# A change to a kernel

A Trainium2 kernel in raw Bass. Each change is traced through the code before it is run; then its result is given, and at the end why.

## The inputs

From the reference program:

~~~python
D_MODEL = 1024
BATCH = 1
SEQ = 512
DEPTH = 1
GRID_W = 64
CTX_LEN = 256
N_DIR = 2
N_MOD = 6
NORM_EPS = 1e-6
RWKV_HEAD = 64
RWKV_HEADS = 8
D_RWKV = RWKV_HEADS * RWKV_HEAD
LORA_W = 64
LORA_A = 64
LORA_G = 128
RWKV_COLS = 3 * D_RWKV + LORA_W + LORA_A + LORA_G
GN_EPS = 64e-5
MLSTM_HEADS = 4
MLSTM_DQK = 64
MLSTM_DV = 128
D_MLSTM_QK = MLSTM_HEADS * MLSTM_DQK
D_MLSTM = MLSTM_HEADS * MLSTM_DV
MLSTM_CHUNK = 64
IN_SIZES = (RWKV_COLS, 2 * D_MLSTM_QK, D_MLSTM, N_DIR * MLSTM_HEADS, N_DIR * MLSTM_HEADS, D_MLSTM, D_MODEL, D_MODEL)
IN_COLS = RWKV_COLS + 2 * D_MLSTM_QK + 2 * D_MLSTM + 2 * N_DIR * MLSTM_HEADS + 2 * D_MODEL
PEER_HEADS = 8
N_KEYS = 128
N_EXPERTS = N_KEYS * N_KEYS
PEER_TOPK = 16
PEER_QDIM = 256
KEY_DIM = PEER_QDIM // 2
PEER_BLOCK = 128
kernel_name = "hybrid_rwkv7_mlstm_peer_dit_layer"
~~~

The reference program's inputs, by name, type and shape:

~~~text
x: float32 [1, 512, 1024]
c: float32 [1, 1024]
ctx: float32 [1, 256, 1024]
c_ctx: float32 [1024]
ada_w: float32 [1, 1024, 6144]
ada_b: float32 [1, 6144]
norm1_g: float32 [1, 1024]
w_in: float32 [1, 1024, 5392]
rwkv_conv: float32 [1, 3, 1792]
rwkv_w0: float32 [1, 2, 512]
rwkv_w_up: float32 [1, 2, 64, 512]
rwkv_a0: float32 [1, 2, 512]
rwkv_a_up: float32 [1, 2, 64, 512]
rwkv_g_up: float32 [1, 128, 512]
rwkv_k_k: float32 [1, 512]
rwkv_k_a: float32 [1, 512]
rwkv_r_k: float32 [1, 512]
rwkv_ln_w: float32 [1, 512]
rwkv_ln_b: float32 [1, 512]
mlstm_conv: float32 [1, 3, 512]
mlstm_i_b: float32 [1, 2, 4]
mlstm_f_b: float32 [1, 2, 4]
mlstm_norm_g: float32 [1, 512]
w_branch_a: float32 [1, 512, 1024]
w_branch_b: float32 [1, 512, 1024]
w_out: float32 [1, 1024, 1024]
norm2_g: float32 [1, 1024]
peer_wq: float32 [1, 1024, 2048]
peer_keys: float32 [1, 8, 2, 128, 128]
peer_u: float32 [1, 16384, 1024]
peer_v: float32 [1, 16384, 1024]
final_g: float32 [1024]
~~~

## The kernel

This version passes the check below. Parts that the changes do not touch are left out, as marked.

~~~python
from contextlib import ExitStack
import numpy as np
import concourse.bass as bass
from concourse import mybir
F32 = mybir.dt.float32
F32R = mybir.dt.float32r
U32 = mybir.dt.uint32
ALU = mybir.AluOpType
ACT = mybir.ActivationFunctionType
AX = mybir.AxisListType
P = 128
D = 1024
# ... lines 13 to 22 left out
C = 64
# ... lines 24 to 27 left out
MC = 128
# ... lines 29 to 31 left out
class Count:
    def __init__(self, eng, sem):
        self.eng, self.sem, self.n = eng, sem, 0
    def __call__(self, ins):
        ins.then_inc(self.sem, 1)
        self.n += 1
        self.eng.wait_ge(self.sem, self.n)
class Steps:
    def __init__(self, sem, names):
        self.sem, self.names = sem, list(names)
    def start(self, eng):
        eng.sem_inc(self.sem, 1)
    def wait(self, eng, i, name):
        eng.wait_ge(self.sem, i * len(self.names) + (self.names.index(name) + 2))
    def wait_last(self, eng, i):
        eng.wait_ge(self.sem, i * len(self.names) + 1)
    def mark(self, ins):
        ins.then_inc(self.sem, 1)
def product(pe, out, wh, wl, xh, xl, first, last):
    pe.matmul(out, wh, xh, start=first, stop=False)
# ... lines 52 to 72 left out
class Modulation:
# ... lines 74 to 100 left out
    def turn(self, pe):
# ... lines 102 to 115 left out
def phase_modulation(nc, a, b, h_dram):
    with ExitStack() as ctx:
        sb = alloc(nc, ctx)
        def sem(name):
            return b.semaphore(nc, name)
# ... lines 121 to 149 left out
        def _(act):
# ... lines 151 to 160 left out
            for j in range(KT):
                act.wait_ge(scaled, 2 * j + 2)
                for s, (lo, hi) in enumerate(((0, TX), (TX, TX + TC))):
# ... lines 164 to 173 left out
        def _(pe):
# ... lines 175 to 183 left out
            mod.turn(pe)
        @block.vector
        def _(v):
# ... lines 187 to 192 left out
            link(v.reciprocal(rs[:], rs[:]))
# ... lines 194 to 197 left out
            for k in range(KT):
                for s, (src, lo, hi) in enumerate(((xx, 0, TX), (xc, TX, TX + TC))):
                    v.scalar_tensor_tensor(out=h[:, k, lo:hi], in0=src[:, k, :], scalar=scale[:, s, k:k + 1],
                                           in1=rs[:, lo:hi], op0=ALU.mult, op1=ALU.mult).then_inc(scaled, 1)
def phase_projection(nc, a, b):
    with ExitStack() as ctx:
        sb = alloc(nc, ctx)
        def sem(name):
            return b.semaphore(nc, name)
# ... lines 207 to 257 left out
        def _(act):
            act.wait_ge(small_in, 32)
            for k in range(2):
                act.sem_inc(taps[k], 1)
# ... lines 262 to 266 left out
            with act.Fori(0, n_r) as i:
                for k in range(2):
                    act.wait_ge(mm_done[k], i + 1)
                    t = i * 2 + k
                    act.activation(b.fX[:, bass.ds(t, 1), :], ps_x[k][:].unsqueeze(1), ACT.Copy,
                                   scale=cw[:, bass.ds(t, 1), 1]).then_inc(centre[k], 1)
                    act.activation(b.fC[:, bass.ds(t, 1), :], ps_c[k][:, 0:TC].unsqueeze(1), ACT.Copy,
                                   scale=cw[:, bass.ds(t, 1), 1]).then_inc(centre[k], 1)
# ... lines 275 to 286 left out
        def _(v):
            with v.Fori(0, n_r) as i:
                for k in range(2):
# ... lines 290 to 292 left out
                    o = b.fX[:, bass.ds(t, 1), :].rearrange("p o (r w) -> p (o r) w", w=GRID_W)
                    zc, oc = ps_c[k][:, 0:TC], b.fC[:, bass.ds(t, 1), :].rearrange("p o w -> p (o w)")
                    v.scalar_tensor_tensor(out=o[:, :, 1:], in0=z[:, :, :-1], scalar=cw[:, bass.ds(t, 1), 0],
                                           in1=o[:, :, 1:], op0=ALU.mult, op1=ALU.add)
                    v.scalar_tensor_tensor(out=oc[:, 1:], in0=zc[:, :-1], scalar=cw[:, bass.ds(t, 1), 0],
                                           in1=oc[:, 1:], op0=ALU.mult, op1=ALU.add).then_inc(one, 1)
                    v.wait_ge(one, i * 2 + k + 1)
                    v.scalar_tensor_tensor(out=o[:, :, :-1], in0=z[:, :, 1:], scalar=cw[:, bass.ds(t, 1), 2],
                                           in1=o[:, :, :-1], op0=ALU.mult, op1=ALU.add)
                    v.scalar_tensor_tensor(out=oc[:, :-1], in0=zc[:, 1:], scalar=cw[:, bass.ds(t, 1), 2],
# ... lines 303 to 319 left out
def phase_values(nc, a, b):
    with ExitStack() as ctx:
        sb = alloc(nc, ctx)
        def sem(name):
            return b.semaphore(nc, name)
# ... lines 325 to 369 left out
        def _(v):
            v.memset(b.vM[:, :, :, DV:], 1.0).then_inc(ones_col, 1)
            link = Count(v, dve)
            for s, (z, n) in enumerate(((b.qX, TX), (b.qC, TC))):
# ... lines 374 to 383 left out
def rwkv_masks():
    r = np.arange(C)
    out = np.zeros((C, 2, N_MASKS, C), np.float32)
    for z in range(2):
        first = (lambda s, t: s < t) if z == 0 else (lambda s, t: s > t)
        s_t = first(r[:, None], r[None, :])
# ... lines 390 to 397 left out
        for n, size in enumerate(LEVELS):
            out[:, z, M_OFF + n] = off(size) & t_s
    return np.concatenate([out, out], 0)
def phase_rwkv_features(nc, a, b, f, T, tag):
    nch = T // C
    with ExitStack() as ctx:
        sb = alloc(nc, ctx)
        def sem(name):
            return b.semaphore(nc, name + tag)
# ... lines 407 to 411 left out
        first = sb("w65_first" + tag, [P, nch, C + 1])
# ... lines 413 to 427 left out
        def _(act):
# ... lines 429 to 431 left out
            act.activation(tmp[:], b.kk[:, :, 0:T], ACT.Square).then_inc(sq_done, 1)
            for z in range(2):
                for c in range(PAIRS):
# ... lines 435 to 444 left out
                    act.activation(b.qa[:, z, c, 0:T], ps[2 * (n % 2) + 1][:, 0:T], ACT.Tanh,
# ... lines 446 to 465 left out
        def _(v):
# ... lines 467 to 471 left out
            for c in range(PAIRS):
                m = v.tensor_scalar(b.kk[:, c, 0:T], f[:, 4 + c, :], vecs[:, 4, c:c + 1], None, ALU.mult)
            m.then_inc(sq_in, 1)
            link(v.memset(first[:], 0.0))
            link(v.memset(first[:, :, 0:1], 1.0))
            for z in range(2):
# ... lines 478 to 482 left out
                for c in range(PAIRS):
                    v.wait_ge(dec_done, z * PAIRS + c + 1)
                    w = w65[:, c].rearrange("p n t -> p (n t)")
                    g = b.G[:, z, c, 0:nch * (C + 1)]
                    if z:
                        w, g = w[:, ::-1], g[:, ::-1]
                    v.tensor_tensor_scan(out=g, data0=w, data1=first[:].rearrange("p n t -> p (n t)"), initial=0.0,
# ... lines 490 to 496 left out
            link(v.reciprocal(tmp[:], tmp[:]))
            link(v.tensor_tensor(b.kk[:, :, 0:T], b.kk[:, :, 0:T], tmp[:], ALU.mult))
            for z in range(2):
                v.wait_ge(a_done, (z + 1) * PAIRS)
                qa, ke = b.qa[:, z, :, 0:T], b.ke[:, z, :, 0:T]
                link(v.tensor_scalar(qa, qa, 0.5, 0.5, ALU.mult, ALU.add))
                for c in range(PAIRS):
                    m = v.tensor_scalar(ke[:, c], qa[:, c], vecs[:, 5, c:c + 1], one_ka[:, c:c + 1], ALU.mult, ALU.add)
                link(m)
                link(v.tensor_tensor(ke, ke, f[:, 4:8, :], ALU.mult))
                link(v.tensor_tensor(qa, qa, b.kk[:, :, 0:T], ALU.mult))
def phase_rwkv_scan(nc, a, b, f, T, tag, need_out):
    nch = T // C
    with ExitStack() as ctx:
        sb = alloc(nc, ctx)
        def sem(name):
            return b.semaphore(nc, name + tag)
        def each(name, shape):
            return [sb(f"{name}{g}" + tag, shape) for g in range(2)]
        RW = 3 * C
        pr, ginv = each("pr", [P, PAIRS, RW]), each("ginv", [P, PAIRS, C])
        diagonal = {n: each(n, [P, PAIRS, P]) for n in ("pd", "qs", "ks", "vs", "lt", "mt", "qt", "kt", "ti", "td", "xd")}
        pd, qs, ks, vs, lt, mt, qt, kt, ti, td, xd = diagonal.values()
        at, bt, vv, ro = (each(n, [P, PAIRS, C]) for n in ("at", "bt", "vv", "ro"))
        rr, uu, st, tm = (each(n, [P, PAIRS, C]) for n in ("rr", "uu", "st", "tm"))
        psw = [[ctx.enter_context(nc.psum_tensor(f"ps_rs{g}{k}" + tag, [P, 2, 512], F32)) for k in range(2)]
               for g in range(2)]
        pe_names = ["Q", "K", "T", "V"] + [x + str(s) for s in LEVELS for x in ("X", "Y", "YT")
                                           if x + str(s) != f"Y{LEVELS[-1]}"] + ["R", "U"] + ["O"] * need_out + ["S"]
        prep_names = ["gi", "p", "q", "k"] + ["rho"] * need_out
        copy_names = ["vs", "pd"] + ["ro"] * need_out
        dve_names = (["tt_m", "td"] + ["bt"] * need_out + ["mt"]
                     + ["at"] * need_out + [x + str(s) for s in LEVELS for x in ("x", "ti", "td")
                                          if x + str(s) != f"ti{LEVELS[-1]}"] + ["s1", "s2"])
        act_names = ["lt", "qt", "kt", "ti", "v", "r", "u"] + ["out"] * need_out
        pe_s = [Steps(sem(f"rws_pe{g}"), pe_names) for g in range(2)]
        dve_s = [Steps(sem(f"rws_dve{g}"), dve_names) for g in range(2)]
        act_s = [Steps(sem(f"rws_act{g}"), act_names) for g in range(2)]
        prep_s = [Steps(sem(f"rws_prep{g}"), prep_names) for g in range(2)]
        copy_s = [Steps(sem(f"rws_copy{g}"), copy_names) for g in range(2)]
        unit, state_in = sem("rws_unit"), sem("rws_state")
        zeroed = sem("rws_zeroed")
        turn = sem("rws_turn")
        block = ctx.enter_context(nc.Block())
        def start_of(i, g, stride, base=0):
            return i * stride + base if g == 0 else i * (-stride) + ((nch - 1) * stride + base)
        def mask(g, m, shape):
            ap = b.masks[:, g, m, :]
            for _ in shape[1:-1]:
                ap = ap.unsqueeze(1)
            return ap.to_broadcast(shape)
        def wide(g, k, lo):
            return psw[g][k][:, :, 0:2 * RW].rearrange("p b (m x) -> p b m x", x=RW)[:, :, :, lo:lo + C]
        def quad(t):
            return t[:].rearrange("p (b m) x -> p b m x", b=2)
        def blocks(t):
            for h in range(2):
                part = slice(h * C, (h + 1) * C)
                yield part, t[part, :, part]
        def both_blocks(eng_op, t):
            for part, block_ in blocks(t):
                m = eng_op(part, block_)
            return m
        def flat(t):
            return t[:].rearrange("p m x -> p (m x)")
        def quad_part(ap):
            return ap.rearrange("p (b m) x -> p b m x", b=2)
        def in_chunks(eng, body):
            with eng.Fori(0, nch - 1) as i:
                body(i, True)
            body(nch - 1, False)
        @block.gpsimd
        def _(g_):
            for pair in diagonal.values():
                for t in pair:
                    g_.memset(t[:], 0.0).then_inc(zeroed, 1)
        @block.scalar
        def _(act):
            act.wait_ge(zeroed, 2 * len(diagonal))
            for g in range(2):
                act_s[g].start(act)
                act.activation(pr[g][:, :, 2 * C:], b.unit[:].unsqueeze(1).to_broadcast([P, PAIRS, C]),
                               ACT.Copy).then_inc(unit, 1)
            def values(n, g):
                copy_s[g].mark(both_blocks(lambda part, o: act.activation(
                    o, f[part, 8:12, bass.ds(start_of(n, g, C), C)], ACT.Copy), vs[g]))
            def keys(n, g):
                prep_s[g].wait(act, n, "rho" if need_out else "p")
                copy_s[g].mark(both_blocks(lambda part, o: act.activation(o, pr[g][part, :, 0:C], ACT.Copy), pd[g]))
                if need_out:
                    copy_s[g].mark(act.activation(ro[g][:], pr[g][:, :, C:2 * C], ACT.Copy))
            for g in range(2):
                copy_s[g].start(act)
                values(0, g)
                keys(0, g)
            def body(i, more):
                for g in range(2):
                    pe_s[g].wait(act, i, "Q")
                    dve_s[g].wait(act, i, "bt" if need_out else "tt_m")
                    act_s[g].mark(both_blocks(lambda part, o: act.activation(
                        quad_part(o), wide(g, 0, 0)[part], ACT.Copy), lt[g]))
                    act_s[g].mark(both_blocks(lambda part, o: act.activation(
                        quad_part(o), wide(g, 0, 2 * C)[part], ACT.Copy, scale=-1.0), qt[g]))
                for g in range(2):
                    pe_s[g].wait(act, i, "K")
                    dve_s[g].wait(act, i, "at" if need_out else "mt")
                    act_s[g].mark(both_blocks(lambda part, o: act.activation(
                        quad_part(o), wide(g, 1, 2 * C)[part], ACT.Copy), kt[g]))
                for g in range(2):
                    pe_s[g].wait(act, i, "T")
                    act_s[g].mark(act.activation(flat(ti[g]), psw[g][0][:, 0, :], ACT.Copy))
                    pe_s[g].wait(act, i, "V")
                    act_s[g].mark(act.activation(vv[g][:], psw[g][0][:, 1, 0:PAIRS * C].rearrange(
                        "p (m x) -> p m x", m=PAIRS), ACT.Copy))
                if more:
                    for g in range(2):
                        values(i + 1, g)
                for g in range(2):
                    pe_s[g].wait(act, i, "R")
                    act_s[g].mark(act.activation(rr[g][:], psw[g][0][:, 0, 0:PAIRS * C].rearrange(
                        "p (m x) -> p m x", m=PAIRS), ACT.Copy))
                for g in range(2):
                    pe_s[g].wait(act, i, "U")
                    act_s[g].mark(act.activation(uu[g][:], psw[g][1][:, 1, 0:PAIRS * C].rearrange(
                        "p (m x) -> p m x", m=PAIRS), ACT.Copy))
                if need_out:
                    for g in range(2):
                        pe_s[g].wait(act, i, "O")
                        act_s[g].mark(act.activation(b.rwo[:, g, :, bass.ds(start_of(i, g, C), C)],
                                                     psw[g][0][:, 0, 0:PAIRS * C].rearrange("p (m x) -> p m x", m=PAIRS),
                                                     ACT.Copy))
                if more:
                    for g in range(2):
                        keys(i + 1, g)
            in_chunks(act, body)
        @block.tensor
        def _(pe):
            for g in range(2):
                pe_s[g].start(pe)
# ... lines 636 to 638 left out
            def body(i, more):
                for k, (name, step, buf) in enumerate((("Q", "q", qs), ("K", "k", ks))):
                    for g in range(2):
                        if k == 0:
                            prep_s[g].wait(pe, i, prep_names[-1])
                            dve_s[g].wait_last(pe, i)
                            act_s[g].wait_last(pe, i)
                        pe.sem_inc(turn, 1)
                        for m in range(PAIRS):
                            mm = pe.matmul(psw[g][k][:, m // 2, (m % 2) * RW:(m % 2 + 1) * RW],
                                           buf[g][:, m, :], pr[g][:, m, :], start=True, stop=True)
                        pe_s[g].mark(mm)
                for g in range(2):
                    dve_s[g].wait(pe, i, "bt" if need_out else "td")
                    act_s[g].wait(pe, i, "qt")
                    copy_s[g].wait(pe, i, "vs")
                    pe.sem_inc(turn, 1)
# ... lines 656 to 658 left out
                    pe_s[g].mark(mm)
# ... lines 660 to 662 left out
                    pe_s[g].mark(mm)
                for n, s in enumerate(LEVELS):
                    for g in range(2):
# ... lines 666 to 669 left out
                        pe.sem_inc(turn, 1)
# ... lines 671 to 673 left out
                        pe_s[g].mark(mm)
                    for g in range(2):
# ... lines 676 to 678 left out
                        pe.sem_inc(turn, 1)
                        if s != LEVELS[-1]:
# ... lines 681 to 683 left out
                            pe_s[g].mark(mm)
# ... lines 685 to 687 left out
                        pe_s[g].mark(mm)
                for g in range(2):
                    act_s[g].wait(pe, i, "v")
                    copy_s[g].wait(pe, i, copy_names[-1])
                    pe.sem_inc(turn, 1)
# ... lines 693 to 696 left out
                    pe_s[g].mark(mm)
                for g in range(2):
                    dve_s[g].wait(pe, i, f"td{LEVELS[-1]}")
                    act_s[g].wait(pe, i, "r")
                    pe.sem_inc(turn, 1)
# ... lines 702 to 704 left out
                    pe_s[g].mark(mm)
                for g in range(2):
                    act_s[g].wait(pe, i, "u")
                    pe.sem_inc(turn, 1)
                    if need_out:
# ... lines 710 to 714 left out
                        pe_s[g].mark(mm)
                    for m in range(PAIRS):
                        o = psw[g][1][:, 1, m * C:(m + 1) * C]
                        pe.matmul(o, kt[g][:, m, :], vv[g][:, m, :], start=True, stop=False)
                        mm = pe.matmul(o, qt[g][:, m, :], uu[g][:, m, :], start=False, stop=True)
                    pe_s[g].mark(mm)
            in_chunks(pe, body)
        @block.vector
        def _(v):
            v.wait_ge(zeroed, 2 * len(diagonal))
            for g in range(2):
                dve_s[g].start(v)
                if not need_out:
                    v.memset(pr[g][:, :, C:2 * C], 0.0).then_inc(state_in, 1)
                    v.memset(st[g][:], 0.0).then_inc(state_in, 1)
                else:
                    v.tensor_copy(st[g][:], b.state[:, g]).then_inc(state_in, 1)
            v.wait_ge(state_in, 2 if need_out else 4)
            small = [P, PAIRS, C]
            four = [P, 2, 2, C]
            def prepare(i, g, what):
                t0 = start_of(i, g, C)
                cur = b.G[:, g, :, bass.ds(start_of(i, g, C + 1, 1 - g), C)]
                prev = b.G[:, g, :, bass.ds(start_of(i, g, C + 1, g), C)]
                if what == "gi":
                    m = v.reciprocal(ginv[g][:], cur)
                elif what == "p":
                    m = v.tensor_tensor(pr[g][:, :, 0:C], b.kk[:, :, bass.ds(t0, C)], prev, ALU.mult)
                elif what == "rho":
                    m = v.tensor_tensor(pr[g][:, :, C:2 * C], f[:, 0:4, bass.ds(t0, C)], cur, ALU.mult)
                else:
                    prep_s[g].wait(v, i, "gi")
                    to, src = (qs[g], b.qa) if what == "q" else (ks[g], b.ke)
# ... lines 748 to 754 stand in the diff
                    prepare(0, g, what)
            def body(i, more):
                for g in range(2):
                    dve_s[g].wait_last(v, i)
                for g in range(2):
                    pe_s[g].wait(v, i, "Q")
                    dve_s[g].mark(v.tensor_tensor(quad(tm[g]), wide(g, 0, 0), mask(g, M_NEG1_ST, four), ALU.mult))
                    dve_s[g].wait(v, i, "tt_m")
                    dve_s[g].mark(both_blocks(lambda part, o: v.tensor_tensor(
                        o, tm[g][part], b.unit[part].unsqueeze(1).to_broadcast([C, PAIRS, C]), ALU.add), td[g]))
                    if need_out:
                        dve_s[g].mark(v.tensor_tensor(quad(bt[g]), wide(g, 0, C), mask(g, M_NEG_INCL, four), ALU.mult))
                for g in range(2):
                    pe_s[g].wait(v, i, "K")
                    dve_s[g].mark(both_blocks(lambda part, o: v.tensor_tensor(
                        quad_part(o), wide(g, 1, 0)[part], mask(g, M_STRICT, four)[part], ALU.mult), mt[g]))
                    if need_out:
                        dve_s[g].mark(v.tensor_tensor(quad(at[g]), wide(g, 1, C), mask(g, M_INCL, four), ALU.mult))
                for n, s in enumerate(LEVELS):
                    for g in range(2):
                        pe_s[g].wait(v, i, f"X{s}")
                        dve_s[g].mark(v.tensor_tensor(
                            xd[g][:].rearrange("p m (h x) -> p (m h) x", x=C),
                            psw[g][0][:, 1, :].rearrange("p (m x) -> p m x", x=C), mask(g, M_OFF + n, [P, 2 * PAIRS, C]),
                            ALU.mult))
                    for g in range(2):
                        if s != LEVELS[-1]:
                            pe_s[g].wait(v, i, f"Y{s}")
                            dve_s[g].mark(v.tensor_tensor(flat(ti[g]), flat(ti[g]), psw[g][1][:, 0, :], ALU.subtract))
# ... lines 784 to 790 stand in the diff
                        prepare(i + 1, g, "rho")
                for g in range(2):
                    pe_s[g].wait(v, i, "S")
                    dve_s[g].mark(v.tensor_tensor(tm[g][:], psw[g][1][:, 1, 0:PAIRS * C].rearrange(
                        "p (m x) -> p m x", m=PAIRS), st[g][:], ALU.add))
                    dve_s[g].wait(v, i, "s1")
                    dve_s[g].mark(v.tensor_tensor(
                        st[g][:], tm[g][:],
                        b.G[:, g, :, bass.ds(start_of(i, g, C + 1, C * (1 - g)), 1)].to_broadcast(small), ALU.mult))
            in_chunks(v, body)
            if not need_out:
                for g in range(2):
                    dve_s[g].wait_last(v, nch)
                    v.tensor_copy(b.state[:, g], st[g][:]).then_inc(state_in, 1)
def phase_rwkv_output(nc, a, b):
    f = b.fX
    with ExitStack() as ctx:
        sb = alloc(nc, ctx)
        def sem(name):
            return b.semaphore(nc, name)
# ... lines 811 to 827 left out
        def _(act):
            act.activation(gd[:], f[:, 13, :], ACT.Tanh, scale=0.5).then_inc(tanh_done, 1)
            for n, (z, c) in enumerate(units):
                act.wait_ge(centred, n + 1)
                act.activation(sq[:, z, c], b.rwo[:, z, c], ACT.Square).then_inc(squared, 1)
            for n, (z, c) in enumerate(units):
# ... lines 834 to 836 left out
        def _(pe):
            for n, (z, c) in enumerate(units):
# ... lines 839 to 841 left out
            for n, (z, c) in enumerate(units):
# ... lines 843 to 859 left out
        def _(v):
            link = Count(v, dve)
            for n, (z, c) in enumerate(units):
# ... lines 863 to 865 left out
            link(v.tensor_tensor(bonus[:], b.ke[:, 0], b.ke[:, 1], ALU.add))
# ... lines 867 to 874 left out
            link(v.reciprocal(sq[:], sq[:]))
# ... lines 876 to 895 left out
def phase_mlstm_gates(nc, a, b):
    T = TX + TC
    NCH = T // MC
    with ExitStack() as ctx:
        sb = alloc(nc, ctx)
        def sem(name):
            return b.semaphore(nc, name)
# ... lines 903 to 946 left out
        def _(v):
            link = Count(v, dve)
            for lo, hi, rev in ((0, 32, False), (32, GROWS, True)):
                for dst, src in (((0, TC), (TX, T)), ((TC, T), (0, TX))):
                    s = b.gates[lo:hi, :, src[0]:src[1]]
# ... lines 952 to 979 left out
            for lo, hi in ((0, 32), (32, GROWS)):
                for k in range(5):
                    src = chunks(rows[lo:hi, k])
                    dst = (b.g_rows[lo:hi, k] if k < 3 else b.g_turn[lo:hi, k - 3])
                    m_ = v.tensor_copy(chunks(dst), src[:, :, ::-1] if lo else src)
# ... lines 985 to 990 left out
        def _(pe):
# ... lines 992 to 1001 left out
            mod.turn(pe)
def phase_mlstm(nc, a, b, q, T, v0, n0, tag, need_out):
    nch = T // MC
    with ExitStack() as ctx:
        sb = alloc(nc, ctx)
        def sem(name):
            return b.semaphore(nc, name + tag)
# ... lines 1009 to 1013 left out
        qa = sb("mqa" + tag, [P, 2, MC])
# ... lines 1015 to 1017 left out
        def pipelined(first, second):
            names = []
            for u in range(UNITS + 1):
                if u < UNITS:
                    names += [f"{x}{u}" for x in first]
# ... lines 1023 to 1025 left out
        pool_names = [x for z in range(2) for x in [f"k{z}0", f"k{z}1"] + [f"q{z}"] * need_out + [f"v{z}"]]
        pe_names = pipelined(["S"], ["N"])
        if need_out:
            act_names = pipelined(["kt", "e"], ["ab"])
            dve_names = []
            for u in range(UNITS + 1):
                dve_names += [f"m{u}", f"qa{u}"] * (u < UNITS)
# ... lines 1033 to 1037 left out
        pool_s, pe_s, act_s, dve_s = (Steps(sem(n), names) for n, names in (
            ("mls_pool", pool_names), ("mls_pe", pe_names), ("mls_act", act_names), ("mls_dve", dve_names)))
        zeroed, state_in = sem("mls_zero"), sem("mls_state")
        block = ctx.enter_context(nc.Block())
        units = [(u, u // MH, u % MH) for u in range(UNITS)]
        def start_of(i, z):
            return i * MC if z == 0 else i * (-MC) + (nch - 1) * MC
# ... lines 1045 to 1047 left out
        def _(g):
            pool_s.start(g)
            g.memset(kz[:], 0.0).then_inc(zeroed, 1)
            g.wait_ge(zeroed, 1)
            with g.Fori(0, nch) as i:
                pe_s.wait_last(g, i)
                dve_s.wait_last(g, i)
                for z in range(2):
                    t0 = start_of(i, z)
                    for par in range(2):
                        lo = par * DQK
                        pool_s.mark(g.tensor_copy(kz[lo:lo + DQK, z, par::2, :], q[lo:lo + DQK, 2:4, bass.ds(t0, MC)]))
                        pool_s.wait(g, i, f"k{z}{par}")
                    if need_out:
                        pool_s.mark(g.tensor_copy(qc[:, z], q[:, 0:2, bass.ds(t0, MC)]))
                    pool_s.mark(g.tensor_copy(vc[:, z], b.vM[:, bass.ds(chunk_of(i, z) + v0, 1), :, :].rearrange(
# ... lines 1064 to 1066 left out
        def _(pe):
            pe_s.start(pe)
            with pe.Fori(0, nch) as i:
                for u, z, h in units + [(UNITS, 0, 0)]:
                    k = u % 2
                    if u < UNITS:
# ... lines 1073 to 1076 left out
                        rows = b.g_rows[:, 1 - need_out:(3 if need_out else 2), bass.ds(i * MC + n0 * MC, MC)]
                        if need_out:
                            pe.matmul(ps_s[k][:, 0:MC], kz[:, z, h, :], qc[:, z, h // 2, :], start=True, stop=True)
                        pe.transpose(ps_s[k][:, MC:2 * MC], kz[:, z, h, :], b.ident[:])
                        pe_s.mark(pe.matmul(ps_b[k][:, (0 if need_out else MC):(3 if need_out else 2) * MC],
                                            b.select[:, u, :], rows, start=True, stop=True))
                    if u:
                        w, zw, hw = units[u - 1]
                        k = w % 2
                        if need_out:
                            dve_s.wait(pe, i, f"P{w}")
                            pe.matmul(ps_n[k][:, 0:MC], vc[:, zw, hw, 0:DV], pw[:, k], start=True, stop=False)
                            pe.matmul(ps_n[k][:, 0:MC], b.mC[:, w, 0:DV], qa[:, k], start=False, stop=True)
                            pe.matmul(ps_n[k][:, MC:2 * MC], b.ones[:], pw[:, k], start=True, stop=False)
                            pe.matmul(ps_n[k][:, MC:2 * MC], b.mC[:, w, DV:DV + 1].to_broadcast([P, P]), qa[:, k],
                                      start=False, stop=True)
                        act_s.wait(pe, i, f"kt{w}")
                        pe_s.mark(pe.matmul(ps_c[k][:, 0:DV + 1], ktw[:, k], vc[:, zw, hw, :], start=True, stop=True))
        @block.scalar
        def _(act):
            act_s.start(act)
            with act.Fori(0, nch) as i:
                for u, z, h in units + [(UNITS, 0, 0)]:
                    k = u % 2
                    if u < UNITS:
                        pe_s.wait(act, i, f"S{u}")
                        row = h + 32 * z
                        act_s.mark(act.activation(ktw[:, k], ps_s[k][:, MC:2 * MC], ACT.Copy,
                                                  scale=b.g_cols[:, bass.ds(i + n0, 1), COL_W, row]))
                        if need_out:
                            dve_s.wait(act, i, f"m{u}")
                            act_s.mark(act.activation(pw[:, k], pw[:, k], ACT.Exp))
                    if u and need_out:
                        k = (u - 1) % 2
                        pe_s.wait(act, i, f"N{u - 1}")
                        act_s.mark(act.activation(ab[:, k], ps_n[k][:, MC:2 * MC], ACT.Abs))
        @block.vector
        def _(v):
            dve_s.start(v)
            if not need_out:
                v.memset(b.mC[:], 0.0).then_inc(state_in, 1)
                v.wait_ge(state_in, 1)
            with v.Fori(0, nch) as i:
                for u, z, h in units + [(UNITS, 0, 0)]:
                    k = u % 2
                    if u < UNITS and need_out:
                        row = h + 32 * z
                        pe_s.wait(v, i, f"S{u}")
                        dve_s.mark(v.scalar_tensor_tensor(out=pw[:, k], in0=ps_b[k][:, 0:MC],
                                                          scalar=b.g_cols[:, bass.ds(i + n0, 1), COL_C, row],
                                                          in1=b.m_mask[:, z], op0=ALU.add, op1=ALU.min))
                        dve_s.mark(v.tensor_tensor(qa[:, k], ps_b[k][:, MC:2 * MC], qc[:, z, h // 2, :], ALU.mult))
                    if u:
                        w, zw, hw = units[u - 1]
                        kw = w % 2
                        pe_s.wait(v, i, f"N{w}")
                        end = MC + (MC - 1 if zw == 0 else 0)
                        if need_out:
# ... lines 1135 to 1137 left out
                            dve_s.mark(v.reciprocal(ab[:, kw], ab[:, kw]))
                            dve_s.wait(v, i, f"rc{w}")
                            dve_s.mark(v.tensor_tensor(b.mh[:, zw, hw, bass.ds(start_of(i, zw), MC)],
# ... lines 1141 to 1144 left out
                    if u < UNITS and need_out:
                        act_s.wait(v, i, f"e{u}")
                        dve_s.mark(v.tensor_tensor(pw[:, k], ps_s[k][:, 0:MC], pw[:, k], ALU.mult))
def phase_mlstm_output(nc, a, b):
    with ExitStack() as ctx:
        sb = alloc(nc, ctx)
        def sem(name):
            return b.semaphore(nc, name)
# ... lines 1153 to 1162 left out
        def _(act):
            for z, h in units:
                act.activation(sq[:, z, h], b.mh[:, z, h], ACT.Square).then_inc(squared, 1)
            for n, (z, h) in enumerate(units):
# ... lines 1167 to 1169 left out
        def _(pe):
            for n, (z, h) in enumerate(units):
# ... lines 1172 to 1174 left out
        def _(v):
# ... lines 1176 to 1178 left out
            link(v.reciprocal(sq[:], sq[:]))
# ... lines 1180 to 1185 left out
def phase_merge(nc, a, b, h_dram):
    with ExitStack() as ctx:
        sb = alloc(nc, ctx)
        def sem(name):
            return b.semaphore(nc, name)
# ... lines 1191 to 1235 left out
        def _(pe):
# ... lines 1237 to 1243 left out
            with pe.Fori(0, half) as i:
                for k in range(2):
# ... lines 1246 to 1251 left out
                    for n, y in enumerate((b.ya, b.yb)):
# ... lines 1253 to 1291 left out
        def _(v):
            link = Count(v, dve)
            for k in range(2):
                v.sem_inc(m_used[k], 1)
                v.sem_inc(x_done[k], 1)
# ... lines 1297 to 1304 left out
            with v.Fori(0, half) as i:
                for k in range(2):
# ... lines 1307 to 1312 left out
                    v.tensor_tensor(merged[:, bass.ds(i * 2 + k, 1), :], sg[:, 2 * k:2 * k + 1], sg[:, 2 * k + 1:2 * k + 2],
                                    ALU.add).then_inc(m_used[k], 1)
            v.wait_ge(x_in, 16)
            with v.Fori(0, half) as i:
                for k in range(2):
                    v.wait_ge(w_mm[k], i + 1)
                    t = i * 2 + k
                    v.scalar_tensor_tensor(out=b.x1[:, bass.ds(t, 1), :], in0=ps[4 * k][:].unsqueeze(1),
                                           scalar=gt[:, bass.ds(t, 1)], in1=x[:, bass.ds(t, 1), :],
# ... lines 1322 to 1328 left out
            link(v.reciprocal(rs[:], rs[:]))
# ... lines 1330 to 1338 left out
def phase_route(nc, a, b):
    with ExitStack() as ctx:
        sb = alloc(nc, ctx)
        def sem(name):
            return b.semaphore(nc, name)
# ... lines 1344 to 1374 left out
        dve_s = Steps(sem("rt_dve"), [f"{x}{hh}" for names in groups for hh in range(2) for x in names])
        pool_s = Steps(sem("rt_pool"), ["pick0", "pick1"])
        turn, turn_g = sem("rt_turn"), sem("rt_turn_pool")
# ... lines 1378 to 1389 left out
        def _(g):
# ... lines 1391 to 1394 left out
            def choices(i, hh):
                dve_s.wait(g, i, f"eq{hh}")
                g.sem_inc(turn_g, 1)
# ... lines 1398 to 1412 left out
        def _(pe):
            pe.wait_ge(keys_in, 16)
            with pe.Fori(0, PH) as i:
# ... lines 1416 to 1422 left out
                for k in range(2):
                    pe.wait_ge(q_out[k], i + 2)
                    pe.wait_ge(s_out[k], i + 1)
                    for t in range(TT):
                        mm = pe.matmul(ps_s[k][:, t, :], qT[:, k, t * P:(t + 1) * P],
                                       keys[:, bass.ds(i * 2 + k, 1), :].rearrange("p o n -> p (o n)"),
# ... lines 1429 to 1431 left out
        def _(act):
            for k in range(2):
                act.sem_inc(q_out[k], 1)
                act.sem_inc(s_out[k], 1)
# ... lines 1436 to 1449 left out
        def _(v):
            dve_s.start(v)
            v.wait_ge(iota_in, 16)
            for hh in range(2):
                v.sem_inc(s_free[hh], 1)
            both = [(t, p) for t in range(TT) for p in range(2)]
            def when(i, name, gate=None):
                dve_s.wait(v, i, name)
                v.sem_inc(turn if gate is None else gate, 1)
            with v.Fori(0, PH // 2) as i:
                for hh in range(2):
                    for k in range(2):
                        v.wait_ge(s_out[k], i * 2 + (hh + 2))
                        v.sem_inc(turn, 1)
# ... lines 1464 to 1530 left out
                for hh in range(2):
                    pool_s.wait(v, i, f"pick{hh}")
                    v.sem_inc(turn, 1)
# ... lines 1534 to 1541 left out
def phase_slots(nc, a, b):
    N = TT * PH
    with ExitStack() as ctx:
        sb = alloc(nc, ctx)
        def sem(name):
            return b.semaphore(nc, name)
# ... lines 1548 to 1550 left out
        sub_done, exp_done, dve, src_done, turned, out = (
            sem(f"sl_{n}") for n in ("sub", "exp", "dve", "src", "turned", "out"))
# ... lines 1553 to 1579 left out
def phase_weights(nc, a, b, w_dram):
# ... lines 1581 to 1583 left out
    with ExitStack() as ctx:
        sb = alloc(nc, ctx)
        def sem(name):
            return b.semaphore(nc, name)
# ... lines 1588 to 1590 left out
        cur = sb("w_token", [P, 2, 2])
# ... lines 1592 to 1595 left out
        built_p, fetched, turn = sem("w_built_pool"), sem("w_fetched"), sem("w_turn")
# ... lines 1597 to 1601 left out
        def _(sp):
            sp.dma_start(iota[:], a["iota"]).then_inc(small_in, 16)
            for half in range(2):
                sp.sem_inc(stored[half], 16)
# ... lines 1606 to 1619 left out
        def _(v):
            v.wait_ge(small_in, 16)
            def body(o, half, g, s, n):
                v.wait_ge(mm[s], n + 1)
                t = o * (2 * HALF) + g * (2 * SUB) + (half * HALF + s * SUB)
                for k in range(SUB - 1):
                    v.tensor_scalar(oi[:, s, k], iota[:], b.slots[:, 0, bass.ds(t + k, 1)],
                                    b.slots[:, 2, bass.ds(t + k, 1)], ALU.is_equal, ALU.mult)
                v.tensor_tensor(oj[:, s], iota[:].unsqueeze(1).to_broadcast([P, SUB, NK]),
                                b.slots[:, 1, bass.ds(t, SUB)].unsqueeze(2).to_broadcast([P, SUB, NK]),
                                ALU.is_equal).then_inc(built[s], 1)
            tokens(v, body)
        @block.gpsimd
        def _(g_):
            g_.wait_ge(small_in, 16)
            g_.sem_inc(built_p, 2)
            def body(o, half, g, s, n):
                t = o * (2 * HALF) + g * (2 * SUB) + (half * HALF + s * SUB + SUB - 1)
                g_.wait_ge(built_p, n * 2 + (s + 1))
                g_.sem_inc(turn, 1)
                g_.tensor_copy(cur[:, s], b.slots[:, 0::2, bass.ds(t, 1)].rearrange("p k o -> p (k o)")).then_inc(fetched, 1)
                g_.wait_ge(fetched, n * 2 + (s + 1))
                g_.wait_ge(mm[s], n + 1)
                g_.sem_inc(turn, 1)
                g_.tensor_scalar(oi[:, s, SUB - 1], iota[:], cur[:, s, 0:1], cur[:, s, 1:2],
                                 ALU.is_equal, ALU.mult).then_inc(built_p, 1)
            tokens(g_, body)
        @block.tensor
        def _(pe):
            for s in range(2):
                pe.sem_inc(mm[s], 1)
            def body(o, half, g, s, n):
                pe.wait_ge(built[s], n + 1)
                pe.wait_ge(built_p, n * 2 + (s + 3))
                pe.wait_ge(evac[s], n + 1)
                for k in range(SUB):
                    m = pe.matmul(ps[s][:, k, :], oi[:, s, k], oj[:, s, k], start=True, stop=True)
                m.then_inc(mm[s], 1)
            tokens(pe, body)
        @block.scalar
        def _(act):
            for s in range(2):
                act.sem_inc(evac[s], 1)
            def body(o, half, g, s, n):
                act.wait_ge(mm[s], n + 2)
                act.wait_ge(stored[half], o * 16 + 16)
                act.activation(wb[:, half, :, bass.ds(g * (2 * SUB) + s * SUB, SUB)].rearrange("p j t -> p t j"),
                               ps[s][:], ACT.Copy).then_inc(evac[s], 1)
            tokens(act, body)
def phase_experts(nc, a, b, w_dram):
    G = 4
# ... lines 1671 to 1673 left out
    with ExitStack() as ctx:
        sb = alloc(nc, ctx)
        def sem(name):
            return b.semaphore(nc, name)
# ... lines 1678 to 1686 left out
        w_in = [sem(f"ex_w_in{g}") for g in range(G)]
        u_hi, u_lo, v_hi, v_lo, a_mm, gelu, gated, g_hi, g_lo, y_mm, y_add, zeroed = (sem(f"ex_{n}") for n in (
# ... lines 1689 to 1697 left out
        def _(sp):
            def load_u(i, g, wait=True):
                if wait:
                    sp.wait_ge(u_lo, i * G + (g - RAW + 1))
                sp.dma_start(u_raw[:, g % RAW], j_tile(a["uT"], i, g)).then_inc(u_in[g % RAW], 16)
            def load_vw(i, first=False):
                for g in range(G):
                    if not first:
                        sp.wait_ge(gated, i * G + (g - G + 1))
                    sp.dma_start(wr[:, g], j_tile(w_dram, i, g)).then_inc(w_in[g], 16)
                for g in range(G):
                    if not first or g >= RAW:
                        sp.wait_ge(v_lo, i * G + (g - RAW + 1))
# ... lines 1711 to 1719 left out
        def _(act):
# ... lines 1721 to 1725 left out
            def body(i, more):
                for g in range(G):
                    act.wait_ge(a_mm, i * G + (g + 1))
                    act.activation(ga[:, g], ps_a[g][:], ACT.Gelu).then_inc(gelu, 1)
                    act.wait_ge(v_in[g % RAW], (i * half + (g // RAW + 1)) * 16)
                    act.activation(vh[:, g], v_raw[:, g % RAW], ACT.Copy).then_inc(v_hi, 1)
                    act.wait_ge(gated, i * G + (g + 1))
                    act.activation(gh[:, g], ga[:, g], ACT.Copy).then_inc(g_hi, 1)
                if more:
                    for g in range(G):
                        split_u(i + 1, g)
            in_rounds(act, body)
        @block.vector
        def _(v):
            def split_u(i, g):
                v.wait_ge(u_hi, i * G + (g + 1))
# ... lines 1742 to 1744 left out
            v.memset(b.acc[:], 0.0).then_inc(zeroed, 1)
            v.wait_ge(zeroed, 1)
            v.sem_inc(y_add, KT)
            def body(i, more):
                for g in range(G):
                    v.wait_ge(w_in[g], i * 16 + 16)
                    v.wait_ge(gelu, i * G + (g + 1))
                    v.tensor_tensor(ga[:, g], ga[:, g], wr[:, g], ALU.mult).then_inc(gated, 1)
                    v.wait_ge(v_hi, i * G + (g + 1))
                    v.tensor_tensor(vl[:, g], v_raw[:, g % RAW], vh[:, g], ALU.subtract).then_inc(v_lo, 1)
                    v.wait_ge(g_hi, i * G + (g + 1))
                    v.tensor_tensor(gl[:, g], ga[:, g], gh[:, g], ALU.subtract).then_inc(g_lo, 1)
                for m in range(KT):
                    v.wait_ge(y_mm, i * KT + (m + 1))
                    v.wait_ge(y_add, i * KT + (m + 1))
                    v.tensor_tensor(b.acc[:, m], b.acc[:, m], ps_y[m % 4][:], ALU.add).then_inc(y_add, 1)
                    if more and m % 2:
                        split_u(i + 1, m // 2)
            in_rounds(v, body)
        @block.tensor
        def _(pe):
            def body(i, more):
                for g in range(G):
                    pe.wait_ge(u_lo, i * G + (g + 1))
                    for j in range(KT):
                        w = slice(j * P, (j + 1) * P)
                        mm = product(pe, ps_a[g][:], uh[:, g, w], ul[:, g, w], b.h2h[:, j, :], b.h2l[:, j, :],
                                     j == 0, j == KT - 1)
                    mm.then_inc(a_mm, 1)
                for m0 in range(0, KT, 4):
                    for gs in ((0, 1, 2), (3,)) if m0 == 0 else ((0, 1, 2, 3),):
                        for m in range(m0, m0 + 4):
                            if gs[0] == 0:
                                pe.wait_ge(y_add, i * KT + (m + 5))
                            for g in gs:
                                if m == 0 or g == 3:
                                    pe.wait_ge(g_lo, i * G + (g + 1))
                                w = slice(m * P, (m + 1) * P)
                                mm = product(pe, ps_y[m % 4][:], vh[:, g, w], vl[:, g, w], gh[:, g], gl[:, g],
                                             g == 0, g == G - 1)
                            if gs[-1] == G - 1:
                                mm.then_inc(y_mm, 1)
# ... lines 1787 to 1790 left out
        def sem(name):
            return b.semaphore(nc, name)
# ... lines 1793 to 1994 left out
~~~

## The check

Each version is built for the chip and then run in the instruction-level simulator with its race detector on. The run must end, and the outputs must be finite and agree with the reference within bounds. A version can fail by a data race, a semaphore race, a deadlock, NaN or inf, wrong values, a read of memory that it has not written, or a refusal by the build. The simulator fills memory that was never written with NaN and refuses most reads of bytes that still belong to an earlier tile.

## Change 1, to the kernel above

~~~diff
--- before.py
+++ after.py
@@ -748,7 +748,7 @@
                     m = both_blocks(lambda part, o: v.tensor_tensor(
                         o, src[part, g, :, bass.ds(t0, C)], ginv[g][part], ALU.mult), to)
                 prep_s[g].mark(m)
-            share = [[("gi", 0)], [("gi", 1), ("p", 0)], [("p", 1), ("q", 0)], [("q", 1), ("k", 0)], [("k", 1)]]
+            share = [(["gi"], []), (["p"], ["gi"]), (["q"], ["p"]), (["k"], ["q"]), ([], ["k"])]
             for g in range(2):
                 prep_s[g].start(v)
                 for what in prep_names:
@@ -784,7 +784,7 @@
                         pe_s[g].wait(v, i, f"YT{s}")
                         dve_s[g].mark(v.tensor_tensor(flat(td[g]), flat(td[g]), psw[g][1][:, 1, :], ALU.subtract))
                     if more:
-                        for what, g in share[n]:
+                        for what in share[n][g]:
                             prepare(i + 1, g, what)
                 if more and need_out:
                     for g in range(2):
~~~

### Trace

1. Hunk one: `share` becomes five two-element tuples of name lists, meant as `share[n][g]`, instead of lists of `(what, g)` pairs. Hunk two: the loop header changes from `for what, g in share[n]:` to `for what in share[n][g]:`; the call `prepare(i + 1, g, what)` stays. Buffers reached are `ginv`, `pr`, `qs`, `ks` of each group; semaphores are `prep_s[0]` and `prep_s[1]`. No shapes or banks change, and no instruction is new in kind.

2. Tables compared. Old: gi0; gi1, p0; p1, q0; q1, k0; k1. New, if both columns are visited: column 0 is gi, p, q, k at n = 0..3, and column 1 is gi, p, q, k at n = 1..4. As a set of (n, g, what) the two tables agree, save for the order inside one n. The value of `LEVELS` is left out; the passing code indexes `share[n]` over it, and all five entries were needed to prepare both groups.

3. Question: which `g` does `share[n][g]` see? The old header bound `g` itself, from the pairs. The new one binds only `what`. The line `if more:` is indented one level less than `pe_s[g].wait(v, i, f"YT{s}")`, which is in the body of the second `for g in range(2):` of the level loop. So `if more:` is a sibling of that loop, inside `for n, s in enumerate(LEVELS):`. Python leaves `g` at its last value, 1, when the loop ends. The header therefore always reads `share[n][1]`.

4. Levels by hand in a body with `more` true: n = 0 gives `[]`; n = 1 `["gi"]`; n = 2 `["p"]`; n = 3 `["q"]`; n = 4 `["k"]`. Each call is `prepare(i + 1, 1, what)`. Group 1 gets its four steps where it had them before. Column 0 is never read, so no gi, p, q or k of group 0 is emitted in the body. No NameError arises, since `g` is a bound local of `body`.

5. Group 0 marks, `need_out` false. `prep_names` is gi, p, q, k, length 4. `prep_s[0].start(v)` gives 1, and the prologue loop over `prep_names` is untouched and adds 4, so the value is 5. PE on trip 0 waits for `prep_names[-1]`, k: 0*4 + (3+2) = 5, which is met. In the body of trip 0, DVE adds nothing to `prep_s[0]`, since the rho block needs `need_out`. The value stays 5.

6. Waiters. At the end of trip 0, ACT runs `keys(i + 1, g)` with g = 0, and `prep_s[g].wait(act, n, "p")` asks for 1*4 + (1+2) = 7. The value is 5 and no other engine marks `prep_s[0]`. ACT stops. PE on trip 1 waits `prep_s[0]` for 4 + 5 = 9, also never reached. DVE on trip 1 waits at `pe_s[0].wait(v, 1, "Q")`, which PE cannot mark. The three engines wait for ever.

7. `need_out` true: length 5, prologue value 6. Trip 0 adds only rho for group 0, from the separate `for g in range(2)` block, giving 7. `keys(1, 0)` waits for rho: 5 + (4+2) = 11. It blocks here too. So whichever scan phase runs first stops; with CTX_LEN 256 the context has nch = 4, so the Fori has 3 trips and the stop comes within the first two.

8. Could an earlier fault show? Up to the stop, the group 1 sequence is ordered as before: q and k wait through `prep_s[g].wait(v, i, "gi")`, and gi is marked at n = 1, before n = 3, so that wait is met. The prologue's values for both groups stay complete, so trip 0 computes on written data. Removing group 0 preparations removes writes to `ginv[0]`, `pr[0]`, `qs[0]` and `ks[0]`; that adds no unordered access. In trip 0 with `need_out`, the remaining rho write to `pr[0][:, :, C:2*C]` keeps its place after the level loop.

9. Stale group 0 values would give wrong numbers, but no engine gets past the `prep_s[0]` wait to use them. Build legality is untouched, since every emitted instruction existed before. The deadlock is certain on every schedule, because the missing increments are absent from the program. The forecast is a hang at the start of the second chunk of the first scan.

Verdict before the run: it deadlocks (chance of passing: 2 in 100).

### Result

The version deadlocked.

~~~text
DeadlockException: Deadlock detected!
simulate(): machine quiescent with 10 timeline(s) still parked — deadlock:
  The program has branches, so an instruction said to be still to come may never run.
  Core 0: PE is stuck at I-7761 (FusedRegOps, just before kernel.py:648): rws_prep0_c (Sem198) is 5 and must be >= 9. Everything found on this core that adds to it has run; DVE I-3214 (TensorTensor, kernel.py:748) is the last in program order.
  Core 0: ACT is stuck at I-2571 (Activation, kernel.py:585): rws_prep0_c (Sem198) is 5 and must be >= 7. Everything found on this core that adds to it has run; DVE I-3214 (TensorTensor, kernel.py:748) is the last in program order.
  Core 0: SP is stuck at I-3522 (EventSemaphore, just before kernel.py:425): barrier_Pool_Activation_PE_DVE_SP_release (Sem97) is 0 and must be >= 1. PL I-3525 (EventSemaphore) would add 4, but comes 1 instruction after I-3524, where PL is stuck; 11 more instructions would add to it.
  Core 0: DVE is stuck at I-3240 (TensorTensor, kernel.py:761): rws_pe0_c (Sem192) is 22 and must be >= 23. PE 
~~~

## Trying a fix

Step 3 found it: `share[n][g]` sees only `g` = 1. Steps 5 and 6 give the message's numbers: `rws_prep0_c` stays at 5, while ACT needs 7 and PE needs 9. The repair must bind `g` to both groups where `share[n][g]` is read.

~~~diff
--- before.py
+++ after.py
@@ -785,6 +785,7 @@
                         dve_s[g].mark(v.tensor_tensor(flat(td[g]), flat(td[g]), psw[g][1][:, 1, :], ALU.subtract))
                     if more:
-                        for what in share[n][g]:
-                            prepare(i + 1, g, what)
+                        for g in range(2):
+                            for what in share[n][g]:
+                                prepare(i + 1, g, what)
                 if more and need_out:
                     for g in range(2):
~~~

Both columns are now visited, so each group again gets gi, p, q and k once per trip, at the old levels, and `prep_s[0]` reaches 7 and 9 in turn. Inside a level, group 0's step now precedes group 1's; they touch different buffers and semaphores. Each group's own order is kept, and every preparation still follows the same level waits. The remaining risk is small: a race check sensitive to that swapped order. Chance of passing: 96 in 100.

The patched version passed the check.

The run confirms that binding `g` in its own loop removes the deadlock and shows no second fault; the patched version was not run on a chip. The patch cures the fault: the missing preparations of group 0 are emitted again. It adds no wait that the kernel before the change lacked: the waits for `gi` in group 0's q and k come back with those steps. It gives up no part of the change. Only the order inside a level differs from the kernel before the change, group 0 now coming first, and the check accepts it.

## Why change 1 failed

The deciding rule comes from the code: a wait for a count that the semaphore has not reached can never end when no increment of it is in flight and no instruction still to run increments it. Before the change, the header `for what, g in share[n]:` took `g` from each pair, so the value left by the inner `for g in range(2):` did no harm. A chip would hang too (not run); the Trainium skill's page on debugging hangs names unsatisfiable semaphore waits as a usual cause.

The trace in hindsight. The forecast was right. Step 3 decided it, and steps 5 and 6 hold against the message. In step 7, the values 6, 7 and 11 follow from the code, but the failing run never reached that phase.

Step 2 had only the passing code's use of `share` to put the length of `LEVELS` at five. The value 22 of `rws_pe0_c` confirms it: 1 for the start plus 21 names means five levels. Step 6's claim that no other engine marks `prep_s[0]` leaned on left-out PE lines; the message confirms that everything found adding to it has run. Of the two cases of steps 5 to 7, the run stopped in the one without `need_out`: the counts 7 and 9 fit four names in `prep_names`, not five. That the suffix `_c` stands for the context is inferred, since the calls are left out. The patched version, with both groups prepared, runs to the end.

To carry over. When a change drops a name from a `for` target but the body still uses it, find which loop, enclosing or already ended, last binds that name at that point, then count the increments per semaphore for each value it should have taken.
